# A change to a kernel

A Trainium2 kernel in Tile for eight cores. Each change is traced through the code before it is run; then its result is given, and at the end why.

## The inputs

From the reference program:

~~~python
D_MODEL = 1024
BATCH = 1
SEQ = 1024
DEPTH = 2
N_META = 16
ATT_HEAD_DIM = 64
ATT_HEADS = D_MODEL // ATT_HEAD_DIM
ATT_KV_HEADS = ATT_HEADS // 8
ATT_WIDTH = ATT_HEADS * ATT_HEAD_DIM
ATT_KV_WIDTH = ATT_KV_HEADS * ATT_HEAD_DIM
WINDOW = 128
ATT_BLOCK = 128
ROT_DIM = ATT_HEAD_DIM // 4
ROPE_THETA = 500000.0
M_HEADS = 4
M_V_DIM = D_MODEL // M_HEADS
M_QK_DIM = M_V_DIM // 2
M_WIDTH = M_HEADS * M_V_DIM
M_QK_WIDTH = M_HEADS * M_QK_DIM
CHUNK = 64
CONV_K = 4
MIX_WIDTH = ATT_WIDTH + M_WIDTH
SPLIT_SIZES = (ATT_WIDTH, ATT_KV_WIDTH, ATT_KV_WIDTH, ATT_WIDTH,
               M_QK_WIDTH, M_QK_WIDTH, M_WIDTH, M_HEADS, M_HEADS, M_WIDTH, M_WIDTH)
IN_WIDTH = sum(SPLIT_SIZES)
EPS = 1e-6
NEG = -1e30
kernel_name = "hymba_swa_sink_mlstm_hybrid"
_drawn_inputs = setup_float32
def setup_float32(seed: int = 0) -> dict:
    key = jax.random.key(0)
    ks = jax.random.split(key, 13)
    f32 = jnp.float32
    n = lambda k, shape, s: jax.random.normal(k, shape, f32) * s
    return {
        "x": n(ks[0], (BATCH, SEQ, D_MODEL), 1.0),
        "meta": n(ks[1], (N_META, D_MODEL), 1.0),
        "norm_g": 1.0 + n(ks[2], (DEPTH, D_MODEL), 0.02),
        "w_in": n(ks[3], (DEPTH, D_MODEL, IN_WIDTH), D_MODEL ** -0.5),
        "attn_q_norm_g": 1.0 + n(ks[4], (DEPTH, ATT_HEAD_DIM), 0.02),
        "attn_k_norm_g": 1.0 + n(ks[5], (DEPTH, ATT_HEAD_DIM), 0.02),
        "attn_sink": n(ks[6], (DEPTH, ATT_HEADS), 0.5),
        "mlstm_conv_w": n(ks[7], (DEPTH, CONV_K, 2 * M_QK_WIDTH), CONV_K ** -0.5),
        "mlstm_conv_b": n(ks[8], (DEPTH, 2 * M_QK_WIDTH), 0.02),
        "mlstm_b_i": n(ks[9], (DEPTH, M_HEADS), 0.1),
        "mlstm_b_f": jnp.linspace(3.0, 6.0, M_HEADS, dtype=f32)[None, :] + n(ks[10], (DEPTH, M_HEADS), 0.1),
        "mlstm_out_norm_g": 1.0 + n(ks[11], (DEPTH, M_WIDTH), 0.02),
        "w_out": n(ks[12], (DEPTH, MIX_WIDTH, D_MODEL), 0.5 * MIX_WIDTH ** -0.5),
    }
def setup_float32(seed=0):
    import zlib
    import numpy as np
    out = dict(_drawn_inputs(seed))
    spreads = {}
    factors = {'norm_g': 8.0,
     'attn_q_norm_g': 8.0,
     'attn_k_norm_g': 8.0,
     'attn_sink': 8.0,
     'mlstm_conv_b': 48.505,
     'mlstm_b_i': 64.0,
     'mlstm_out_norm_g': 8.0}
    for name, (base, spread) in spreads.items():
        noise = np.random.default_rng([zlib.crc32(name.encode()), seed]).standard_normal(out[name].shape)
        drawn = base * np.exp(spread * noise) if base else spread * noise
        out[name] = __import__('jax').numpy.asarray(drawn.astype(out[name].dtype))
    for name, factor in factors.items():
        out[name] = (out[name] * factor).astype(out[name].dtype)
    return out
def setup_inputs():
    return {k: jnp.asarray(v).astype(jnp.bfloat16) for k, v in setup_float32(0).items()}
~~~

## The kernel

This version passes the check below. Parts that the changes do not touch are left out, as marked.

~~~python
import math
from contextlib import nullcontext
import numpy as np
from concourse import mybir
import concourse.bass as bass
F = mybir.dt.float32
H = mybir.dt.float16
B = mybir.dt.bfloat16
U = mybir.dt.uint16
A = mybir.ActivationFunctionType
O = mybir.AluOpType
X = mybir.AxisListType.X
ET = mybir.EngineType
LAM = 2.0 ** -9
LNLAM = math.log(LAM)
THR = math.log(4.0 * math.sqrt(128.0) * LAM)
RG = [list(range(8))]
NT = 9
WD = 273
FA, FB = 292, 258
GA, GB = 580, 514
GROUPS = ((0, 1, 2, 3, 4), (5, 6, 7, 8))
def input_shard_spec():
    return {}
# ... lines 25 to 49 left out
def kernel(tc, ins, outs):
# ... lines 51 to 53 left out
    V, S, G, PE = nc.vector, nc.scalar, nc.gpsimd, nc.tensor
    D = nc.sync
# ... lines 56 to 61 left out
    def const(a, name, dt=None):
        return nc.inline_tensor(a.astype(dt) if dt else a, name=name)
    bf = ml_dtypes.bfloat16
    with tc.sbuf_pool(name="cst", bufs=1) as cp, tc.sbuf_pool(name="wk", bufs=2) as wp, \
            tc.psum_pool(name="ps", bufs=1) as pp:
        def ct(shape, dt, name):
            return cp.tile(shape, dt, name=name)
        def pa(shape, dt, name):
            return pp.tile(shape, dt, name=name, tag="A", bufs=3)
        def pb(shape, dt, name):
            return pp.tile(shape, dt, name=name, tag="B", bufs=3)
        NR = 51
# ... lines 74 to 87 left out
        W = [ct([128, 8, 1024 - 128 * l], B, f"W{l}") for l in range(2)]
# ... lines 89 to 95 left out
        def load_w(l, part):
            wv = ins["w_in"][l].rearrange("(k p) c -> p k c", p=128)
            for (o, n, d) in ((pid * 128, 128, 0), (1024 + kvh * 64, 64, 128), (1152 + kvh * 64, 64, 192),
                              (2304 + hp * 128 + (hf * 512 if l else 0), 128, 768), (2816 + hp * 128, 128, 896),
                              (1280 + pid * 128, 128, 256), (5384 + pid * 128, 128, 384),
                              (4360 + pid * 128, 128, 512), (3328 + pid * 128, 128, 640))[part]:
                dst = wqk if l == 0 and d < 256 else W[l][:]
                D.dma_start(dst[:, :, d:d + n], wv[:, :, bass.ds(o, n)])
        def load_if(l):
            D.dma_start(Wif8[l][:], ins["w_in"][l].rearrange("(k p) c -> p k c", p=128)[:, :, 4352:4360])
        def load_wo(l):
            wv = ins["w_out"][l].rearrange("(k p) c -> p k c", p=128)
            for q in range(4):
                D.dma_start(Wo[l][:, 4 * q:4 * q + 4, :], wv[:, 4 * q:4 * q + 4, bass.ds(hf * 512, 512)])
# ... lines 110 to 117 left out
        D.dma_start(rows[36:40, :], ins["mlstm_conv_w"][1, :, bass.ds(oc, 128)])
        D.dma_start(rows[46:47, :], ins["mlstm_conv_b"][1, bass.ds(oc, 128)].unsqueeze(0))
        D.dma_start(rows[47:51, :], ins["norm_g"][1, bass.ds(hf * 512, 512)].rearrange("(k p) -> k p", p=128))
        bif = ct([128, 2, 2], B, "bif")
# ... lines 122 to 167 left out
        vaug = ct([128, NT, 130], H, "vaug")
        qnb = [[ct([128, 7, 64], H, f"qn{l}{i}") for i in range(2)] for l in range(2)]
        C32 = ct([128, 129], F, "C32")
        C16 = ct([128, 129], H, "C16")
# ... lines 172 to 174 left out
        def tn(j):
            return 16 if j == 0 else 128
        def c0(j):
            return 0 if j == 0 else 16 + 128 * (j - 1)
        def sqx(j):
            jk = wp.tile([128, 1152], B, name="jkx", tag="mixm", bufs=1)[:, 0:1024]
            S.activation(jk, xtok[:, j, :], A.Square, accum_out=ssx[:, j + 1:j + 2])
        def xpose(j, e):
            xps = pa([128, 8, 128], B, "xps")
            for k in range(8):
                PE.transpose(xps[:, k, :], xtok[:, j, k * 128:(k + 1) * 128], Ibf[:])
            (e.tensor_copy if e is V else e.copy)(xT[:, j], xps[:])
# ... lines 187 to 193 left out
        def make_if(l):
            tmp = wp.tile([128, 16, 4], F, name="wiftmp", bufs=1)
            V.tensor_tensor(tmp[:].rearrange("p (k s) h -> p k (s h)", s=2), Wif8[l][:],
                            oneh[:].unsqueeze(1).to_broadcast([128, 8, 8]), O.mult)
            wf = wp.tile([128, 8, 2], F, name="wff", bufs=1)
            V.tensor_reduce(wf[:].rearrange("p k s -> p (k s)"), tmp[:], X, O.add)
            if l == 0:
                V.tensor_tensor(Wif[l][:], wf[:], cols[:, 0:8].unsqueeze(2).to_broadcast([128, 8, 2]), O.mult)
            else:
                V.tensor_copy(Wif[l][:], wf[:])
        def scale_w(d, n, ks=range(8)):
            for k in ks:
                V.tensor_scalar(W0h[:, k, d:d + n], (wqk if d == 0 else W[0][:])[:, k, d:d + n], cols[:, k:k + 1], None, O.mult)
        def scale_s(d, n, ks=range(8)):
            for k in ks:
                S.activation(W0h[:, k, d:d + n], (wqk if d == 0 else W[0][:])[:, k, d:d + n], A.Copy, scale=cols[:, k:k + 1])
        def make_diag(i):
            for t in range(5):
                cc_ = (32, 40, 36)[i] + t if t < 4 else 44 + i
                G.tensor_scalar(diag[:, i, t, :], I16[:], cols[:, cc_:cc_ + 1], 1.0, O.mult, O.mult)
        def make_wlo(ks):
            for k in ks:
                V.scalar_tensor_tensor(Wlo[:, k, :], wqk[:, k, 0:192], cols[:, k:k + 1], W0h[:, k, 0:192], O.mult, O.subtract)
        def make_gq():
            for i in range(2):
                G.tensor_scalar(gq2[:, :, i, :], gqk[:, :, 0, :], 0.125, None, O.mult)
            G.tensor_copy(gq2[:, :, 2, :], gqk[:, :, 1, :])
        def prologue():
            for t_, v_ in ((nhalf, -0.5), (ssx, 1.0)):
                V.memset(t_[:], v_)
            G.memset(vm[:], 0.0)
            G.memset(xc[:, :, 0:3], 0.0)
            G.memset(vaug[:, :, 128:130], 1.0)
            G.memset(va[:], 0.0)
            tw = wp.tile([128, 8], F, name="tw", bufs=1)
            S.activation(tw[:], nhalf[:], A.Exp)
            for t_, v_ in ((shI, 0.0), (shJ, 0.0), (gsb, 0.0), (onef, 1.0), (zf, 0.0), (neg, -1e30)):
                V.memset(t_[:], v_)
            V.memset(kT[:].bitcast(F), 0.0)
            G.dma_start(gqk[:, :, 0, :], ins["attn_q_norm_g"][:, :].partition_broadcast(128))
            G.dma_start(gqk[:, :, 1, :], ins["attn_k_norm_g"][:, :].partition_broadcast(128))
            G.dma_start(rope[:], const(rt_np, "c_rope")[:, :, :])
            G.memset(ones[:], 1.0)
            G.memset(oneb[:], 1.0)
            G.memset(snd[0][:], 0)
            V.tensor_copy(I16[:], Ibf[:])
            V.tensor_copy(shI[:, 96:112], Ibf[0:16, 0:16])
            V.tensor_copy(shJ[:, 112:128], Ibf[0:16, 0:16])
            for j in range(3):
                xpose(j, V)
                sqx(j)
            V.tensor_copy(I32[:], Ibf[:])
            jk = wp.tile([128, 1152], B, name="jkx", tag="mixm", bufs=1)[:, 0:1024]
            S.activation(jk[0:16], xm[:], A.Square, accum_out=ssx[0:16, 0:1])
            xpose(3, V)
            sqx(3)
            cps = pb([128, NR], B, "cps")
            PE.transpose(cps[:, 0:32], rows[0:32, :], Ibf[0:32, 0:32])
            xmp = pb([128, 8, 16], B, "xmp")
            for k in range(8):
                PE.transpose(xmp[:, k, :], xm[:, k * 128:(k + 1) * 128], Ibf[0:16, 0:16])
            V.tensor_copy(cols[:, 0:32], cps[:, 0:32])
            V.tensor_copy(xmT[:], xmp[:])
            make_if(0)
        def cols_b():
            cps = pb([128, NR], B, "cps2")
            PE.transpose(cps[:, 32:NR], rows[32:NR, :], Ibf[32:NR, 32:NR])
            V.tensor_copy(cols[:, 32:NR], cps[:, 32:NR])
            V.tensor_copy(biff[:], bif[:])
        def own_x():
            t = pa([128, 8, 128], B, "xop")
            m = pb([128, 4, 16], B, "xmop")
            for g in range(2):
                for k in range(4):
                    PE.transpose(t[:, 4 * g + k, :], xo[:, g, 128 * k:128 * k + 128], Ibf[:])
            for k in range(4):
                PE.transpose(m[:, k, :], xmo[:, 128 * k:128 * k + 128], Ibf[0:16, 0:16])
            S.copy(hT[:, :, 16:144], t[:, 0:4, :])
            S.copy(hT[:, :, 144:272], t[:, 4:8, :])
            S.copy(hT[:, :, 0:16], m[:])
        def compute():
            class Layer:
                pass
            def make(l):
                L = Layer()
                last = l == 1
                cc = 16.0 if last else 1.0
                Wx = W[1][:] if last else W0h
                gtk = wp.tile([128, 4, NT], F, name="gtk")
                rsT = wp.tile([128, 5, NT], F, name="rsT")
                rows_ = [None, None]
                carry = [None]
                st = {}
                def nl(j, k):
                    if not last:
                        return xmT[:, k, :] if j == 0 else xT[:, j - 1, k, :]
                    if j == 0:
                        return nxv[0][:, k // 4, (k % 4) * 144:(k % 4) * 144 + 16]
                    if j < 5:
                        o = (k % 4) * 144 + 16
                        return nxv[0][:, 2 * (j - 1) + k // 4, o:o + 128]
                    o = (k % 4) * 128
                    return nxv[1][:, 2 * (j - 5) + k // 4, o:o + 128]
                def nl2(p, k):
                    if not last:
                        return xT[:, 2 * p:2 * p + 2, k, :]
                    if p < 2:
                        o, s0 = (k % 4) * 144 + 16, 4 * p + k // 4
                        return nxv[0][:, s0:s0 + 3:2, o:o + 128]
                    o, s0 = (k % 4) * 128, 4 * (p - 2) + k // 4
                    return nxv[1][:, s0:s0 + 3:2, o:o + 128]
                def scale(g):
                    scale_a(g)
                    scale_b(g)
                def scale_a(g, fill=None):
                    js = GROUPS[g]
                    a, n = js[0], len(js)
                    if last:
                        v = nxf[g]
                        xi = 289 if g == 0 else 256
                        V.tensor_tensor(ssx[:, max(a, 1):a + n], v[:, 0::2, xi], v[:, 1::2, xi], O.add)
                        if g == 0:
                            V.tensor_tensor(ssx[:, 0:1], v[:, 0, 288:289], v[:, 1, 288:289], O.add)
                    ms = wp.tile([128, 8], F, name="ms")
                    r0 = wp.tile([128, 8], F, name="r0")
                    fence = V.tensor_scalar(ms[:, 0:n], ssx[:, a:a + n], 1.0 / 1024, 1e-6, O.mult, O.add)
                    G.tensor_tensor(r0[:, 0:n], ms[:, 0:n], nhalf[:, 0:n], O.pow)
                    if fill:
                        fill()
                    r16 = wp.tile([128, 8], H, name="r16")
                    L.r16 = r16
                    V.tensor_scalar(r16[:, 0:n], r0[:, 0:n], cc, None, O.mult)
                    V.tensor_scalar(rsT[:, 0, a:a + n], r0[:, 0:n], cc, None, O.mult)
                    V.tensor_scalar(rsT[:, 1, a:a + n], r0[:, 0:n], cc / 2, None, O.mult)
                    V.tensor_scalar(rsT[:, 2, a:a + n], ms[:, 0:n], 1e-6 / cc ** 2, None, O.mult)
                    V.scalar_tensor_tensor(rsT[:, 3, a:a + n], ms[:, 0:n], 128.0 / cc, r0[:, 0:n], O.mult, O.mult)
                    V.tensor_scalar(rsT[:, 4, a:a + n], r0[:, 0:n], cc / 256, None, O.mult)
                    return fence
                def scale_b(g):
                    js, r16 = GROUPS[g], L.r16
                    a = js[0]
                    for js2 in ((0, 1, 2), (3, 4)) if g == 0 else (js,):
                        w = sum(tn(j) for j in js2)
                        b0 = c0(js2[0])
                        t = pb([128, 512], F, "rsb")
                        for j in js2:
                            o = c0(j) - b0
                            PE.matmul(t[:, o:o + tn(j)], r16[:, j - a:j - a + 1].to_broadcast([128, 128]), I16[:, 0:tn(j)], start=True, stop=True)
                        (S.copy if not last and g == 0 else V.tensor_copy)(rsB[:, b0:b0 + w], t[:, 0:w])
                def gates(g):
                    gates_p(g)
                    gates_q(g)
                def gates_p(g):
                    js = GROUPS[g]
                    a, n = js[0], len(js)
                    gp = pb([128, 5, 2], F, "gp")
                    L.gp = gp
                    for j in js:
                        for k in range(8):
                            PE.matmul(gp[0:tn(j), j - a, :], nl(j, k), Wif[l][:, k, :], start=k == 0, stop=k == 7)
                def gates_q(g, fill=None, pre=None):
                    gp = L.gp
                    if g == 0:
                        V.memset(gsb[:, 0, 0:1], -1e30)
                        V.memset(gsb[:, 1, 0:1], 60.0)
                        V.tensor_scalar(gsb[0:16, :, 0], gp[0:16, 0, :], rsT[0:16, 0, 0:1], None, O.mult)
                        V.tensor_tensor(gsb[:, :, 1:5], gp[:, 1:5, :].rearrange("p j s -> p s j"),
                                        rsT[:, 0, 1:5].unsqueeze(1).to_broadcast([128, 2, 4]), O.mult)
                    else:
                        V.tensor_tensor(gsb[:, :, 0:4], gp[:, 0:4, :].rearrange("p j s -> p s j"),
                                        rsT[:, 0, 5:9].unsqueeze(1).to_broadcast([128, 2, 4]), O.mult)
                    gr = pb([128, 2, 128], F, "gr")
                    gst = {}
                    L.gst = gst
                    PE.transpose(gr[:, 0, :], gsb[:, 0, :], I32[:])
                    PE.transpose(gr[:, 1, :], gsb[:, 1, :], I32[:])
                    def gt(name, n=128, dt=F, bufs=1):
                        return wp.tile([128, n], dt, name=name, tag={"Mr": "nax", "aw": "xf"}.get(name, name), bufs=bufs)
                    if pre:
                        pre()
                    xf = gt("xf")
                    V.tensor_scalar(xf[:], gr[:, 1, :], biff[:, l, 1:2], None, O.add)
                    nax = gt("nax")
                    V.scalar_tensor_tensor(nax[:], xf[:], -1.0, xf[:], O.mult, O.min)
                    S.activation(nax[:], nax[:], A.Exp)
                    S.activation(nax[:], nax[:], A.Ln, bias=1.0)
                    if fill:
                        fill()
                    V.scalar_tensor_tensor(xf[:], xf[:], 0.0, nax[:], O.min, O.subtract)
                    Fc = gt("Fc")
                    V.tensor_tensor_scan(Fc[:], xf[:], zf[:], 0.0, O.add, O.add)
                    Gs = gt("Gs")
                    V.scalar_tensor_tensor(Gs[:], gr[:, 0, :], biff[:, l, 0:1], Fc[:], O.add, O.subtract)
                    gm = gt("gmx", 1)
                    V.tensor_reduce(gm[:], Gs[:], X, O.max)
                    gst.update(Fc=Fc, Gs=Gs, gm=gm, gt=gt)
                def gates2(g):
                    a, n = GROUPS[g][0], len(GROUPS[g])
                    gst = L.gst
                    Fc, Gs, gm, gt = gst["Fc"], gst["Gs"], gst["gm"], gst["gt"]
                    gx = pb([128, 64], F, "gx")
                    PE.matmul(gx[0:1, 0:16], gm[:], I32[:, 0:16], start=True, stop=True)
                    PE.matmul(gx[0:1, 16:32], Fc[:, 127:128], I32[:, 0:16], start=True, stop=True)
                    gxs = wp.tile([1, 32], F, name="gxs", bufs=1)
                    V.tensor_copy(gxs[:], gx[0:1, 0:32])
                    rr = wp.tile([1, 128], F, name="rr")
                    V.memset(rr[:], 0.0)
                    init = 0.0
                    if g == 1:
                        V.tensor_copy(rr[0:1, 0:1], carry[0][0:1, 5:6])
                        init = rr[0:1, 0:1]
                    V.tensor_tensor_scan(rr[0:1, 1:n + 1], gxs[0:1, 0:n], gxs[0:1, 16:16 + n], init, O.max, O.add)
                    carry[0] = rr
                    gst.update(rr=rr)
                def gates3(g):
                    a, n = GROUPS[g][0], len(GROUPS[g])
                    gst = L.gst
                    Fc, Gs, gt, rr = gst["Fc"], gst["Gs"], gst["gt"], gst["rr"]
                    gx = pb([128, 64], F, "gx2")
                    PE.matmul(gx[:, 32:33], rr[:], I32[0:1, 0:1], start=True, stop=True)
                    rc = gt("rc", 1)
                    V.tensor_copy(rc[:], gx[:, 32:33])
                    Mr = gt("Mr")
                    V.tensor_tensor_scan(Mr[:], Gs[:], Gs[:], rc[:, 0:1], O.max, O.max)
                    nM = gt("nM", bufs=2)
                    V.tensor_scalar(nM[:], Mr[:], -1.0, None, O.mult)
                    tk = wp.tile([128, 3, 128], F, name="tk", bufs=1)
                    G.tensor_scalar(tk[:, 0, :], Gs[:], LNLAM, None, O.add)
                    bw = gt("bw", 1)
                    V.tensor_scalar(bw[:], Mr[:, 127:128], -1.0, LNLAM, O.mult, O.add)
                    S.activation(tk[:, 1, :], Gs[:], A.Exp, bias=bw[:, 0:1])
                    V.tensor_tensor(Fc[:], nM[:], Fc[:], O.subtract)
                    V.tensor_scalar(Fc[:], Fc[:], THR, 80.0, O.add, O.min)
                    S.activation(tk[:, 2, :], Fc[:], A.Exp)
                    aw = gt("aw")
                    S.activation(aw[:], Mr[:], A.Exp, bias=rc[:, 0:1], scale=-1.0)
                    a16 = gt("a16", 128, H, 2)
                    V.tensor_copy(a16[:], aw[:])
                    dd = gt("dd", 16)
                    V.tensor_scalar(dd[:], I32[:, 0:16], aw[:, 127:128], None, O.mult)
                    gst.update(tk=tk, dd=dd, nM=nM, a16=a16)
                def gates4(g):
                    a, n = GROUPS[g][0], len(GROUPS[g])
                    gst = L.gst
                    tk, dd, nM, a16 = gst["tk"], gst["dd"], gst["nM"], gst["a16"]
                    gk = pb([128, 4, 16], F, "gk")
                    for i in range(3):
                        PE.matmul(gk[:, i, :], tk[:, i, :], I32[:, 0:16], start=True, stop=True)
                    PE.matmul(gk[:, 3, :], onef[:], dd[:], start=True, stop=True)
                    V.tensor_copy(gtk[:, :, a:a + n], gk[:, :, 0:n])
                    rows_[g] = (nM, a16)
                ex, yf = {}, [None]
                def conv_in(p, s):
                    w = 272 if p == 0 else 256
                    b0 = c0(0 if p == 0 else 2 * p + 1)
                    z = pa([128, 272], F, "zcv")
                    wsl = Wx[:, :, 768 + 128 * s:896 + 128 * s]
                    o = w - 256
                    for k in range(8):
                        PE.matmul(z[:, o:w].rearrange("p (a b) -> p a b", b=128), wsl[:, k, :], nl2(p, k), start=k == 0, stop=k == 7)
                    if p == 0:
                        for k in range(8):
                            PE.matmul(z[:, 0:16], wsl[:, k, :], nl(0, k), start=k == 0, stop=k == 7)
                    V.tensor_tensor(xc[:, s, 3 + b0:3 + b0 + w], z[:, 0:w], rsB[:, b0:b0 + w], O.mult)
                def conv_out(p, s):
                    w = 272 if p == 0 else 256
                    b0 = c0(0 if p == 0 else 2 * p + 1)
                    z = pa([128, 272], F, "zcv2")
                    for t in range(4):
                        PE.matmul(z[:, 0:w], diag[:, 2 if last else s, t, :], xc[:, s, b0 + t:b0 + t + w], start=t == 0, stop=False)
                    PE.matmul(z[:, 0:w], diag[:, 2 if last else s, 4, :], ones[:, 0:w], start=False, stop=True)
                    th = wp.tile([128, 272], F, name="thc")
                    S.activation(th[:, 0:w], z[:, 0:w], A.Tanh, scale=0.5)
                    if not last:
                        V.scalar_tensor_tensor(qk[:, s, b0:b0 + w], th[:, 0:w], 1.0, z[:, 0:w], O.add, O.mult)
                        return
                    g = p // 2
                    if p % 2 == 0:
                        ex["q", g] = wp.tile([128, 580], U, name="pay", tag="pay", bufs=1)
                    b0 -= 528 * g
                    V.scalar_tensor_tensor(ex["q", g][:].bitcast(H)[:, b0:b0 + w], th[:, 0:w], 1.0, z[:, 0:w], O.add, O.mult)
                def xch(g):
                    n = 528 - 16 * g
                    o = 4096 * g
                    v = xT[:].rearrange("p a k t -> p (a k t)")[:, o:o + 8 * n].bitcast(H).rearrange("p (r f) -> p r f", r=8)
                    tile_mesh_allgather_device(tc, v, ex["q", g][:].bitcast(H)[:, 0:n], "R P F -> S P R F", replica_groups=RG, stream=f"qk{g}")
                    ex["v", g] = v
                def xch_b(g):
                    n, v = 528 - 16 * g, ex["v", g]
                    return S.copy(qk[:, :, 528 * g:528 * g + n], v[:, bass.ds(hps * 2, 2), :])
                def zq(j, mid=None):
                    T = tn(j)
                    z = pa([128, 256], F, "zq")
                    lo = 128 if last and j == 0 else 0
                    for k in range(8):
                        if mid and k == 4:
                            mid()
                        PE.matmul(z[0:T, lo:256], nl(j, k), Wx[:, k, lo:256], start=k == 0, stop=k == 7 and last, skip_group_check=True)
                        if not last:
                            PE.matmul(z[0:T, 0:192], nl(j, k), Wlo[:, k, :], start=False, stop=k == 7, skip_group_check=True)
                    if lo:
                        V.memset(z[0:T, 0:128], 1.0)
                    z3 = z[0:T, 0:192].rearrange("p (h d) -> p h d", d=64)
                    sq = wp.tile([128, 3, 64], F, name="sqq", bufs=1)
                    S.activation(sq[0:T], z3, A.Square)
                    qg = wp.tile([128, 3, 64], F, name="qg")
                    V.tensor_tensor(qg[0:T], z3, gq2[0:T, l], O.mult)
                    S.activation(va[0:T, j, :], z[0:T, 192:256], A.Copy, scale=rsT[0:T, 0, j:j + 1])
                    ss = wp.tile([128, 4], F, name="ssq")
                    V.tensor_reduce(ss[0:T, 0:3], sq[0:T], X, O.add)
                    rs = wp.tile([128, 4], F, name="rsq")
                    G.tensor_scalar(rs[0:T, 0:3], ss[0:T, 0:3], 1.0 / 64, rsT[0:T, 2, j:j + 1], O.mult, O.add)
                    rs2 = wp.tile([128, 4], F, name="rsq2")
                    G.tensor_tensor(rs2[0:T, 0:3], rs[0:T, 0:3], nhalf[0:T, 0:3], O.pow)
                    cosb = rope[0:T, j, 0:16].unsqueeze(1).to_broadcast([T, 3, 16])
                    ra = wp.tile([128, 3, 16], F, name="ra")
                    rb = wp.tile([128, 3, 16], F, name="rb2")
                    G.tensor_tensor(ra[0:T], qg[0:T, :, 0:16], cosb, O.mult)
                    G.tensor_tensor(rb[0:T, :, 0:8], qg[0:T, :, 8:16], rope[0:T, j, 16:24].unsqueeze(1).to_broadcast([T, 3, 8]), O.mult)
                    G.tensor_tensor(rb[0:T, :, 8:16], qg[0:T, :, 0:8], rope[0:T, j, 24:32].unsqueeze(1).to_broadcast([T, 3, 8]), O.mult)
                    G.tensor_tensor(qg[0:T, :, 0:16], ra[0:T], rb[0:T], O.add)
                    st[j] = dict(qg=qg, rs2=rs2)
                def zq2(j):
                    T = tn(j)
                    qg, rs2 = st[j]["qg"], st[j]["rs2"]
                    qn = qnb[l][j % 2]
                    rsb = rs2[0:T, 0:3].unsqueeze(2).to_broadcast([T, 3, 64])
                    if last:
                        V.tensor_tensor(qn[0:T, 0:5:2, :], qg[0:T], rsb, O.mult)
                    else:
                        n32 = wp.tile([128, 3, 64], F, name="n32")
                        V.tensor_tensor(n32[0:T], qg[0:T], rsb, O.mult)
                        S.copy(qn[0:T, 0:5:2, :], n32[0:T])
                        G.tensor_tensor(qn[0:T, 1:6:2, :], n32[0:T], qn[0:T, 0:5:2, :], O.subtract)
                        G.tensor_copy(qn[0:T, 6, :], qn[0:T, 4, :])
                def zg(j):
                    T = tn(j)
                    z = pa([128, 512], F, "zg")
                    skip = last and j == 0
                    lo = 384 if skip else 0
                    for k in range(8):
                        PE.matmul(z[0:T, lo:512], nl(j, k), Wx[:, k, 256 + lo:768], start=k == 0, stop=k == 7)
                    if not skip:
                        th = wp.tile([128, 384], F, name="thg")
                        S.activation(th[0:T], z[0:T, 0:384], A.Tanh, scale=rsT[0:T, 1, j:j + 1])
                    S.activation(vaug[0:T, j, 0:128], z[0:T, 384:512], A.Copy, scale=rsT[0:T, 0, j:j + 1])
                    if skip:
                        return
                    ga = wp.tile([128, 256], H, name="ga", bufs=3)
                    gmm = wp.tile([128, 128], H, name="gmm", bufs=4)
                    V.scalar_tensor_tensor(ga[0:T], th[0:T, 0:256], 1.0, z[0:T, 0:256], O.add, O.mult)
                    V.scalar_tensor_tensor(gmm[0:T], th[0:T, 256:384], 1.0, ga[0:T, 128:256], O.add, O.mult)
                    st[j].update(ga=ga, gm=gmm)
                def qkT(j):
                    T = tn(j)
                    qn = qnb[l][j % 2]
                    nt = 3 if last else 4
                    t = pb([128, 4, 128], H, "qkt")
                    for i in range(nt):
                        o = 2 * i if i < 3 else 5
                        PE.transpose(t[:, i, 0:T], qn[0:T, o:o + 2, :].rearrange("p h d -> p (h d)"), I16[0:T, 0:T])
                    qT = wp.tile([128, 2, 128], H, name="qT")
                    S.copy(qT[:, :, 0:T], t[:, 0:2, 0:T])
                    V.tensor_copy(kT[:, 0:nt - 2, 128 * j:128 * j + T], t[:, 2:nt, 0:T])
                    st[j]["qT"] = qT
                    if j == 0:
                        vps = pb([128, 128], F, "vps")
                        PE.matmul(vps[:, 0:64], shI[:], va[0:16, 0, :], start=True, stop=True)
                        PE.matmul(vps[:, 64:128], shJ[:], va[0:16, 0, :], start=True, stop=True)
                        V.tensor_copy(vm[:], vps[:])
                def scores(j):
                    if last and j == 0:
                        return
                    T = tn(j)
                    qT = st[j]["qT"]
                    P = wp.tile([128, 2 * WD], H, name="P")
                    den = wp.tile([128, 2], F, name="den")
                    for h in range(2):
                        s = pp.tile([128, WD], F, name="S", tag="S", bufs=2)
                        bd, mt = (0, 257) if h == 0 else (16, 0)
                        PE.matmul(s[0:T], Ibf[:, 0:T], mk0[:, h, :] if j == 0 else mk[:, l, h, :], start=True, stop=False, skip_group_check=True)
                        if j == 1:
                            PE.matmul(s[:, bd:bd + 128], Ibf[:], neg[:], start=False, stop=False, skip_group_check=True)
                        for i in range(1 if last else 2):
                            if j > 0:
                                PE.matmul(s[:, bd:bd + 256], qT[:, h, :], kT[:, i, 128 * (j - 1):128 * (j + 1)], start=False, stop=False, skip_group_check=True)
                            PE.matmul(s[0:T, mt:mt + 16], qT[:, h, 0:T], kT[:, i, 0:16], start=False, stop=i == (0 if last else 1), skip_group_check=True)
                        nmx = wp.tile([128, 1], F, name="nmx", bufs=4)
                        V.tensor_reduce(nmx[0:T], s[0:T], X, O.max, negate=True)
                        S.activation(P[0:T, h * WD:(h + 1) * WD], s[0:T], A.Exp, bias=nmx[0:T], accum_out=den[0:T, h:h + 1])
                    rec = wp.tile([128, 2], F, name="rec")
                    V.tensor_scalar(rec[0:T], den[0:T], rsT[0:T, 3, j:j + 1], None, O.mult)
                    V.reciprocal(rec[0:T], rec[0:T])
                    gr = wp.tile([128, 2, 64], F, name="grc")
                    G.tensor_tensor(gr[0:T], st[j]["ga"][0:T, 0:128].rearrange("p (h d) -> p h d", h=2),
                                    rec[0:T].unsqueeze(2).to_broadcast([T, 2, 64]), O.mult)
                    y = wp.tile([128, 2, 128], H, name="y", bufs=3)
                    st[j].update(P=P, gr=gr, y=y)
                def PT(j):
                    T = tn(j)
                    if last and j == 0:
                        return
                    t = pb([128, 5, 128], H, "pt")
                    P = st[j]["P"]
                    PE.transpose(t[:, 4, 0:T], P[0:T, 161:289], I16[0:T, 0:T])
                    pt = wp.tile([128, 5, 128], H, name="ptS")
                    if j > 0:
                        for i, o in enumerate((0, 128, 289, 417)):
                            PE.transpose(t[:, i, :], P[:, o:o + 128], I16[:])
                        V.tensor_copy(pt[:], t[:, 0:5, :])
                    else:
                        V.tensor_copy(pt[:, 4, 0:T], t[:, 4, 0:T])
                    st[j]["pt"] = pt
                def pv(j):
                    if last and j == 0:
                        return
                    T = tn(j)
                    pt = st[j]["pt"]
                    o = pb([128, 128], F, "pvo")
                    PE.matmul(o[0:T, :], pt[:, 4, 0:T], vm[:], start=True, stop=j == 0, skip_group_check=True)
                    if j > 0:
                        for h in range(2):
                            for b in range(2):
                                PE.matmul(o[:, 64 * h:64 * h + 64], pt[:, 2 * h + b, :], va[:, j - 1 + b, :], start=False,
                                          stop=b == 1, skip_group_check=True)
                    y = st[j]["y"]
                    V.tensor_tensor(y[0:T, 0, :], o[0:T, :], st[j]["gr"][0:T].rearrange("p h d -> p (h d)"), O.mult)
                def ml1(j):
                    if last and j == 0:
                        return
                    T = tn(j)
                    c = slice(c0(j), c0(j) + T)
                    g = 0 if j < 5 else 1
                    nM, a16 = rows_[g]
                    i = j - 5 * g
                    m = pa([128, 3, 128], F, "m")
                    PE.matmul(m[0:T, 1, 0:T], I32[:, i:i + 1].to_broadcast([128, T]), nM[:, 0:T], start=True, stop=True)
                    PE.matmul(m[0:T, 0, 0:T], qk[:, 1, c], qk[:, 0, c], start=True, stop=True)
                    if j > 0:
                        PE.matmul(m[:, 2, 0:T], I16[:, i:i + 1].to_broadcast([128, 128]), a16[:, 0:T], start=True, stop=True)
                    ar = wp.tile([128, 128], F, name="ar")
                    V.scalar_tensor_tensor(ar[0:T, 0:T], m[0:T, 1, 0:T], gtk[0:T, 0, j:j + 1], maskT[0:T, 0:T], O.add, O.min)
                    S.activation(ar[0:T, 0:T], ar[0:T, 0:T], A.Exp)
                    es = wp.tile([128, 128], H, name="es")
                    V.tensor_tensor(es[0:T, 0:T], ar[0:T, 0:T], m[0:T, 0, 0:T], O.mult)
                    st[j]["es"] = es
                    if j > 0:
                        qa = wp.tile([128, 128], H, name="qa")
                        V.tensor_tensor(qa[:], qk[:, 0, c], m[:, 2, :], O.mult)
                        st[j]["qa"] = qa
                def ml2(j):
                    T = tn(j)
                    if not (last and j == 0):
                        o = pb([128, 129], F, "num")
                        if j > 0:
                            PE.matmul(o[0:T], st[j]["qa"][:], C16[:], start=True, stop=False)
                        PE.matmul(o[0:T], st[j]["es"][0:T, 0:T], vaug[0:T, j, 0:129], start=j == 0, stop=True)
                        d = wp.tile([128, 2], F, name="d")
                        V.tensor_scalar(d[0:T, 1:2], o[0:T, 128:129], gtk[0:T, 2, j:j + 1], None, O.max)
                        V.scalar_tensor_tensor(d[0:T, 0:1], o[0:T, 128:129], -1.0, d[0:T, 1:2], O.mult, O.max)
                        V.reciprocal(d[0:T, 0:1], d[0:T, 0:1])
                        V.tensor_scalar(d[0:T, 1:2], d[0:T, 0:1], rsT[0:T, 4, j:j + 1], None, O.mult)
                        jk = wp.tile([128, 128], F, name="jk", bufs=1)
                        dst = wp.tile([128, 1], F, name="ssm")
                        S.activation(jk[0:T], o[0:T, 0:128], A.Square, scale=d[0:T, 0:1], accum_out=dst[0:T])
                        if j == 0:
                            G.tensor_copy(snd[0][:].bitcast(F)[0:16, :, 144], dst[0:16].to_broadcast([16, 8]))
                        else:
                            g, a = (0, j - 1) if j < 5 else (1, j - 5)
                            G.tensor_copy(snd[g][:].bitcast(F)[:, 2 * a:2 * a + 2, 145 if g == 0 else 128], dst[:].to_broadcast([128, 2]))
                        V.scalar_tensor_tensor(st[j]["y"][0:T, 1, :], o[0:T, 0:128], d[0:T, 1:2], st[j]["gm"][0:T], O.mult, O.mult)
                    if j < 8:
                        kv = pb([128, 129], F, "kv")
                        PE.matmul(kv[:], st[j]["kw"][0:T], vaug[0:T, j, 0:129], start=True, stop=True)
                        if j == 0:
                            V.tensor_copy(C32[:], kv[:])
                        else:
                            V.scalar_tensor_tensor(C32[:], C32[:], gtk[:, 3, j:j + 1], kv[:], O.mult, O.add)
                        G.tensor_copy(C16[:], C32[:])
                def yT(j, jk_=None):
                    t = pb([128, 3, 128], H, "yt")
                    doy = j is not None and not (last and j == 0)
                    if doy:
                        T = tn(j)
                        y = st[j]["y"]
                        for i in range(2):
                            PE.transpose(t[:, i, 0:T], y[0:T, i, :], I16[0:T, 0:T])
                    if jk_ is not None:
                        Tk = tn(jk_)
                        PE.transpose(t[0:Tk, 2, :], qk[:, 1, c0(jk_):c0(jk_) + Tk], I16[:])
                        kw = wp.tile([128, 128], H, name="kw", bufs=3)
                        S.activation(kw[0:Tk], t[0:Tk, 2, :], A.Copy, scale=gtk[0:Tk, 1, jk_:jk_ + 1])
                        st[jk_]["kw"] = kw
                    if not doy:
                        return
                    if j < 5:
                        v = snd[0][:].bitcast(H)[:, :, 0:288].rearrange("p s (c t) -> p s c t", c=2)
                    else:
                        v = snd[1][:].bitcast(H)[:, :, 0:256].rearrange("p s (c t) -> p s c t", c=2)
                    if j == 0:
                        for i in range(2):
                            V.tensor_copy(v[:, :, i, 0:16], t[:, i, 0:16].unsqueeze(1).to_broadcast([128, 8, 16]))
                    else:
                        a, o = (j - 1, 16) if j < 5 else (j - 5, 0)
                        for i in range(2):
                            V.tensor_copy(v[:, 2 * a + i, :, o:o + 128], t[:, 0:2])
                def a2a(g):
                    tile_mesh_alltoall_device(tc, rcv[g][:], snd[g][:], replica_groups=RG, stream=f"a2a{l}{g}")
                def op_a(g):
                    rf = rcv[g][:].bitcast(F)
                    nt = 2 if g == 0 else 1
                    q0 = 144 if g == 0 else 128
                    ssum = wp.tile([128, 4, 2], F, name="ssum")
                    V.tensor_tensor(ssum[:, :, 0:nt], rf[:, 0::2, q0:q0 + nt], rf[:, 1::2, q0:q0 + nt], O.add)
                    fence = V.tensor_scalar(ssum[:, :, 0:nt], ssum[:, :, 0:nt], 1.0 / 256, 1e-6, O.mult, O.add)
                    rsm = wp.tile([128, 4, 2], F, name="rsm")
                    i0 = nt - 1 if last else 0
                    G.tensor_tensor(rsm[:, :, i0:nt], ssum[:, :, i0:nt], nhalf[:, 0:4 * (nt - i0)].rearrange("p (a b) -> p a b", a=4), O.pow)
                    r2 = wp.tile([128, 2, 4, 2], B, name="r2")
                    V.tensor_copy(r2[:, 0, :, i0:nt], rsm[:, :, i0:nt])
                    V.tensor_tensor(r2[:, 1, :, i0:nt], rsm[:, :, i0:nt], r2[:, 0, :, i0:nt], O.subtract)
                    ex[g] = r2
                    return fence
                def op_m(g):
                    r2 = ex[g]
                    rh = rcv[g][:].bitcast(H)
                    nt = 2 if g == 0 else 1
                    mix = wp.tile([128, 8, 144], H, name="mixm", tag="mixm", bufs=1)
                    xo_ = 16 if g == 0 else 0
                    wid = xo_ + 128
                    lo = xo_ if last else 0
                    for b in range(2):
                        rb = pa([128, 2, 144], F, "rbm")
                        for i in range(2):
                            hd = 2 * b + i
                            if lo < xo_:
                                for q in range(2):
                                    PE.matmul(rb[:, i, 0:16], r2[:, q, hd, 0:1].to_broadcast([128, 128]), Ibf[:, 0:16], start=q == 0, stop=q == 1)
                            for q in range(2):
                                PE.matmul(rb[:, i, xo_:wid], r2[:, q, hd, nt - 1:nt].to_broadcast([128, 128]), Ibf[:], start=q == 0, stop=q == 1)
                        for i in range(2):
                            for q in range(2):
# ... lines 736 to 739 left out
                def op_b(g, ks=range(16), done=True):
# ... lines 741 to 744 left out
                    def mkk(k):
                        return rh[:, k, lo:wid] if k < 8 else ex[g][1][:, k - 8, lo:wid]
                    if not last:
                        hs = slice(0, 144) if g == 0 else slice(144, 272)
                        nw = wid
                        pay = wp.tile([128, GA if g == 0 else GB], U, name="pay", tag="pay", bufs=1)
                        sq = wp.tile([128, 4, 144], B, name="sqh", bufs=1)
                        ph = pay[:, 0:4 * nw].bitcast(H).rearrange("p (k t) -> p k t", k=4)
                        for b in range(2):
# ... lines 754 to 760 left out
                            S.activation(sq[:, 2 * b:2 * b + 2, 0:nw], hv, A.Square)
                            V.tensor_tensor(ph[:, 2 * b:2 * b + 2, :], hv, gh[:, 2 * b:2 * b + 2].unsqueeze(2).to_broadcast([128, 2, nw]), O.mult)
                        ex[g] = (pay, sq)
                    else:
# ... lines 765 to 768 left out
                        for q in range(nq):
# ... lines 770 to 778 left out
                            po = wp.tile([128, 512], B, name="po")
# ... lines 780 to 785 left out
                def op_c(g):
                    pay, sq = ex[g]
                    n = 2 if g == 0 else 1
                    t = pb([128, 2], F, "ssh")
                    for i in range(n):
                        o = 16 * i if g == 0 else 0
                        for k in range(4):
                            PE.matmul(t[:, i:i + 1], sq[:, k, o:o + 128], oneb[:], start=k == 0, stop=k == 3)
                    q0 = 288 if g == 0 else 256
                    V.tensor_copy(pay[:].bitcast(F)[:, q0:q0 + n], t[:, 0:n])
                    dst = nxA if g == 0 else nxB
                    tile_mesh_allgather_device(tc, dst, pay[:], "R P F -> S P R F", replica_groups=RG, stream=f"agh{g}")
                def h_tok(g):
                    o = 16 if g == 0 else 144
                    t = pa([128, 4, 128], F, "ht")
                    for k in range(4):
                        PE.transpose(t[:, k, :], hT[:, k, o:o + 128], I32[:])
                    S.copy(htok[:, g, :].rearrange("p (k t) -> p k t", k=4), t[:])
# ... lines 804 to 809 left out
                    def at(n):
                        for f in hooks.get(n, ()):
                            fence[0] = f() or fence[0]
# ... lines 813 to 845 left out
            def c(f, *a):
                return lambda: f(*a)
            def cn(f, *a):
                return lambda: f(*a) and None
# ... lines 850 to 858 left out
                def hilo():
                    make_diag(0)
                    make_diag(1)
                    scale_s(0, 256, (6, 7))
                    scale_w(0, 256, range(6))
                    make_wlo(range(4))
# ... lines 865 to 973 left out
~~~

## The check

Each version is built for the chip and then run in the instruction-level simulator with its race detector on. The run must end, and the outputs must be finite and agree with the reference within bounds. A version can fail by a data race, a semaphore race, a deadlock, NaN or inf, wrong values, a read of memory that it has not written, or a refusal by the build. The simulator fills memory that was never written with NaN and refuses most reads of bytes that still belong to an earlier tile. Tile gives a tile its slot at its first write; tiles of one tag take their slots in the order in which the code first writes them, while other ready work may be reordered; a deadlock over slots is found when the kernel is built.

## Change 1, to the kernel above

~~~diff
--- before.py
+++ after.py
@@ -519,7 +519,7 @@
                     qn = qnb[l][j % 2]
                     rsb = rs2[0:T, 0:3].unsqueeze(2).to_broadcast([T, 3, 64])
                     if last:
-                        V.tensor_tensor(qn[0:T, 0:5:2, :], qg[0:T], rsb, O.mult)
+                        G.tensor_tensor(qn[0:T, 0:5:2, :], qg[0:T], rsb, O.mult)
                     else:
                         n32 = wp.tile([128, 3, 64], F, name="n32")
                         V.tensor_tensor(n32[0:T], qg[0:T], rsb, O.mult)
@@ -582,11 +582,10 @@
                         V.tensor_reduce(nmx[0:T], s[0:T], X, O.max, negate=True)
                         S.activation(P[0:T, h * WD:(h + 1) * WD], s[0:T], A.Exp, bias=nmx[0:T], accum_out=den[0:T, h:h + 1])
                     rec = wp.tile([128, 2], F, name="rec")
-                    V.tensor_scalar(rec[0:T], den[0:T], rsT[0:T, 3, j:j + 1], None, O.mult)
-                    V.reciprocal(rec[0:T], rec[0:T])
+                    G.tensor_scalar(rec[0:T], den[0:T], rsT[0:T, 3, j:j + 1], None, O.mult)
                     gr = wp.tile([128, 2, 64], F, name="grc")
                     G.tensor_tensor(gr[0:T], st[j]["ga"][0:T, 0:128].rearrange("p (h d) -> p h d", h=2),
-                                    rec[0:T].unsqueeze(2).to_broadcast([T, 2, 64]), O.mult)
+                                    rec[0:T].unsqueeze(2).to_broadcast([T, 2, 64]), O.divide)
                     y = wp.tile([128, 2, 128], H, name="y", bufs=3)
                     st[j].update(P=P, gr=gr, y=y)
                 def PT(j):
~~~

### Trace

1. The hunks, in order.
 - `zq2`, branch `if last`: the product `qg * rsb` into `qn[0:T, 0:5:2, :]` moves from `V` to `G`. Buffers: `qg` (F, SBUF, bufs 2), `rs2` (F, SBUF), `qnb[1][j % 2]` (H, [128, 7, 64]).
 - `scores`: `rec = den * rsT[.., 3, j]` moves from `V` to `G`.
 - `scores`: `V.reciprocal(rec, rec)` is removed.
 - `scores`: the `gr` product on `G` changes `O.mult` to `O.divide`, with `rec` broadcast over 64 columns as second operand.
 No tag, shape, bank or slot count changes.

2. Memory legality of the `zq2` operand. GpSimd has no PSUM access. `qg = wp.tile([128, 3, 64], F, name="qg")`, `rs2 = wp.tile([128, 4], F, name="rsq2")`, and `qn` comes from `ct`, which is `cp`, an SBUF pool. All three are SBUF. Shapes: out [T, 3, 64], since `0:5:2` picks 0, 2, 4; `qg[0:T]` is [T, 3, 64]; `rsb` is `rs2[0:T, 0:3].unsqueeze(2).to_broadcast([T, 3, 64])`. They agree.
 Mixed dtypes with H output: the else branch already issues `G.tensor_tensor(qn[0:T, 1:6:2, :], n32[0:T], qn[0:T, 0:5:2, :], O.subtract)`, a GpSimd tensor_tensor writing the same strided H form. The operand closes as legal.

3. Order around the `zq2` write. Before it, `G.tensor_tensor(qg[0:T, :, 0:16], ra[0:T], rb[0:T], O.add)` and the `O.pow` into `rs2` run on GpSimd, and `V.tensor_tensor(qg[0:T], z3, gq2[0:T, l], O.mult)` on VectorE. Could the same-engine read of `qg` be stale? Each Q7 core serves its own 16 partitions, and every operand here spans partitions 0 to T-1 with the same start, so no core reads another's partitions. Tile also tracks the read-after-write. The readers are the transposes in `qkT`, through `qn[0:T, o:o + 2, :]`, on TensorE; Tile's semaphore now comes from GpSimd.
 At `last`, `nt = 3`, so `o` is 0, 2, 4 and slots 0:2, 2:4, 4:6 are read. Odd slots 1, 3, 5 are not written by either version here; their initialisation is not in the changed lines and no writer was removed. For j = 0, T = 16; for j = 4 and j = 8, T = 128; buffers alternate 0, 0, 0 with the WAR on the transposes tracked. This closes.

4. A j = 0 check at `last`: `V.memset(z[0:T, 0:128], 1.0)` fills the q part, so `qg` is finite in all three heads.

5. Memory of the `rec` operation: `den = wp.tile([128, 2], F, name="den")`, `rsT` from `wp`, `rec` from `wp`: SBUF throughout. `G.tensor_scalar(..., rsT[0:T, 3, j:j + 1], None, O.mult)` has a [T, 1] pointer scalar in F. The kernel's `G.tensor_scalar(diag[...], I16[:], cols[...], 1.0, O.mult, O.mult)` takes pointer scalars on `G` likewise; a None second operand appears in `G.tensor_scalar(tk[:, 0, :], Gs[:], LNLAM, None, O.add)`. `den` comes from ScalarE `accum_out` for h = 0 and h = 1, both written before `rec`.

6. Is `O.divide` right in sense and legal on GpSimd? Old: gr = ga * (1 / (den * r3)). New: gr = ga / (den * r3), with `in0` = `ga`, `in1` = `rec`. If the ALU computes in0 / in1, the values match to rounding. Is divide accepted by `G.tensor_tensor`? The printed lines use mult, add, subtract and pow in that position; divide appears nowhere. The Trainium skill does not say which ALU ops GpSimd's tensor_tensor accepts; its VectorE page names a DIVIDE ALU op inside Reciprocal. `O.pow`, a harder op, is taken on `G`, so a software core taking divide is plausible. This stays a residual risk for the build.

7. Zero divisor: each row of `s` has its own maximum subtracted, so `den` is at least about 1 from the maximal entry. `rsT[:, 3]` is `ms * 128 / cc * r0`, with `ms` at least 1e-6 and `r0` its inverse root, so positive. The rows read are 0:T, 16 at j = 0 of layer 0, where `rsT` column 0 covers all partitions. No division by zero.

8. Output `gr` is F, `ga` is H, `rec` is F, the same dtypes as before. `gr` is read by `V.tensor_tensor(y[0:T, 0, :], o[0:T, :], st[j]["gr"]...)` in `pv`; Tile orders GpSimd to VectorE as before. The `rec` slot is released after `gr`, and the removed reciprocal carried no hand-written wait. Slots of `rec` (bufs 2) have one writer and one reader per trip, both on `G`; no cycle arises.

9. The `fence` handles returned by `scale_a` and `op_a` are other VectorE instructions, unaffected by removing the reciprocal. Hook lines 813 to 845 are left out, but hooks take functions and not these instructions.

10. Correction to step 3: the buffers alternate as j % 2, so j = 0, 4, 8 share buffer 0 and odd j use buffer 1; the conclusion holds.

11. Weighing: no race, slot or value fault follows from the lines. The riskiest new access is the `O.divide` with broadcast `rec`; its values close by step 7 and its operands by SBUF placement, while builder acceptance rests on software ALU ops already used, such as `O.pow`. The forecast is a pass, with a build refusal as the remaining alternative.

Verdict before the run: it passes the check (chance of passing: 83 in 100).

### Result

The version was refused by the build.

~~~text
AssertionError: tensor_tensor on nc.gpsimd: divide with in0 dt.float16, in1 dt.float32 and out dt.float32 has no Pool-engine datapath: with a floating-point out the Pool engine runs only pow, or add, subtract and mult on floating-point inputs (neuron-cc: NCC_IBIR766 "the Pool engine only supports pow/add/subtract/mult for float TensorTensor", or NCC_IXCG966 / NCC_IXCG083 when in0 is a 32- or 64-bit integer); use nc.vector.tensor_tensor
~~~

## Trying a fix

The message names `tensor_tensor on nc.gpsimd` with divide, in0 float16, in1 and out float32: for a floating-point out, Pool runs only pow, or add, subtract and mult on floating-point inputs. In `scores`, `ga` is H, `rec` and `gr` are F, so the refused call is the `gr` product, whose `O.mult` the change turned into `O.divide` when it removed `V.reciprocal`. Step 6 left this as a risk and inferred acceptance from `O.pow`. A repair must supply 1 / (den * r3) by permitted ops. Restoring `V.reciprocal` would put VectorE back between the two `G` calls. With `nhalf` at -0.5, `O.pow` gives x to the power -0.5, and its product with itself is 1 / x. Both fit on `G`. No other printed line uses divide.

~~~diff
--- before.py
+++ after.py
@@ -584,7 +584,9 @@
                     rec = wp.tile([128, 2], F, name="rec")
                     G.tensor_scalar(rec[0:T], den[0:T], rsT[0:T, 3, j:j + 1], None, O.mult)
+                    G.tensor_tensor(rec[0:T], rec[0:T], nhalf[0:T, 0:2], O.pow)
+                    G.tensor_tensor(rec[0:T], rec[0:T], rec[0:T], O.mult)
                     gr = wp.tile([128, 2, 64], F, name="grc")
                     G.tensor_tensor(gr[0:T], st[j]["ga"][0:T, 0:128].rearrange("p (h d) -> p h d", h=2),
-                                    rec[0:T].unsqueeze(2).to_broadcast([T, 2, 64]), O.divide)
+                                    rec[0:T].unsqueeze(2).to_broadcast([T, 2, 64]), O.mult)
                     y = wp.tile([128, 2, 128], H, name="y", bufs=3)
                     st[j].update(P=P, gr=gr, y=y)
~~~

Every `G.tensor_tensor` in `scores` now uses pow or mult on floating-point inputs, and `gr` has its original form. The base of the pow is positive, and two roundings replace one reciprocal. The in-place steps keep the same partitions and need no new slot. The layer 1 product in `zq2` was not necessarily reached by the refused build, but its mult from F into H is a permitted op. A pass is likely. Chance of passing: 91 in 100.

The patched version passed the check.

The run confirms that pow and mult are accepted on `G` for these float operands, and that two multiplied inverse roots agree with the reference within bounds; the patched version was not run on a chip. The patch cures the fault for the check. It keeps all of `scores`' division work off VectorE, as the change wanted, and gives up only the single divide, for two more Pool calls on `rec`. The `zq2` hunk passed together with it.

## Why change 1 failed

The deciding rule comes from the build's message: an operation is admitted per engine, instruction and dtypes, and divide is not among those that the Pool engine takes for a `tensor_tensor` with floating-point output. Before the change these lines were protected because `V.reciprocal` did the division on VectorE, and the Pool `gr` product was a plain `O.mult`. SBUF placement, shapes and a positive divisor do not enter that rule.

On a chip. The build refuses this version, so no program exists and nothing reaches a chip.

The trace in hindsight. Step 6 went wrong. It asked the right question, "Is divide accepted by `G.tensor_tensor`?", and noted that "divide appears nowhere" among the printed Pool calls. It then answered by analogy: "`O.pow`, a harder op, is taken on `G`, so a software core taking divide is plausible." Difficulty of the arithmetic says nothing about which operations the build admits for an engine.

The printed code pointed the other way. The Pool `tensor_tensor` calls use only mult, add, subtract and pow. An inverse root is written with `nhalf` and `O.pow` on `G`, while the reciprocals before the change are `V.reciprocal`, in `scores` and in `ml2`. That pattern is evidence, not proof. It also held the means of keeping the work on `G`: the patched version builds the reciprocal from the same pow form and a mult.

Step 11 named the divide as the riskiest access, yet still forecast a pass. Step 3's sequence 0, 0, 0 is right for the j it names, 0, 4 and 8, but its word "alternate" was loose; step 10 states the rule, `j % 2`. The value reasoning in step 7 does not bear on a refusal at build, though a positive base is also what the pow in the patched version needs.

To carry over. When a change puts an ALU operation on the Pool engine that no passing Pool call of the same instruction and dtypes uses, check the operation against the engine's permitted list for those dtypes, separately from memory and shape. For a `tensor_tensor` with floating-point output the message limits it to pow, or add, subtract and mult on floating-point inputs.
